# A change to a kernel

A Trainium2 kernel in raw Bass. Each change is traced through the code before it is run; then its result is given, and at the end why.

## The inputs

From the reference program:

~~~python
D_MODEL = 1024
BATCH = 1
SEQ = 512
DEPTH = 2
CHUNK = 64
N_B_LAYERS = DEPTH // 2
N_A_LAYERS = DEPTH - N_B_LAYERS
SSM_EXPAND = 2
SSM_D_INNER = SSM_EXPAND * D_MODEL
SSM_HEAD_DIM = 64
SSM_HEADS = SSM_D_INNER // SSM_HEAD_DIM
SSM_GROUPS = 8
SSM_HEADS_PER_GROUP = SSM_HEADS // SSM_GROUPS
SSM_STATE = 128
SSM_CONV = 4
SSM_CONV_DIM = SSM_D_INNER + 2 * SSM_GROUPS * SSM_STATE
SSM_IN_DIM = 2 * SSM_D_INNER + 2 * SSM_GROUPS * SSM_STATE + SSM_HEADS
SSD_CHUNK = CHUNK
DT_MIN = 0.001
DT_MAX = 0.1
DIFF_HEAD_DIM = 64
DIFF_V_DIM = 2 * DIFF_HEAD_DIM
DIFF_HEADS = D_MODEL // DIFF_V_DIM
DIFF_WIDTH = DIFF_HEADS * DIFF_V_DIM
KV_DIM = DIFF_HEADS * 2 * DIFF_HEAD_DIM + DIFF_WIDTH
Q_BLOCK = 128
ALIBI_MAX_EXP = 8.0
EPS = 1e-5
DEPTH_2 = 1
N_META = 16
D_MIX = D_MODEL
D_POOL = D_MIX // 4
POOL_WINDOWS = (2, 4, 8, 16)
POOL_GROUPS = len(POOL_WINDOWS)
POOL_GW = D_POOL // POOL_GROUPS
D_CONV = D_MIX // 4
CONV_K = 31
D_RNN = D_MIX - D_POOL - D_CONV
RG_HEADS = 8
def setup_inputs(seed=0):
    out = dict(first_inputs(seed))
    for name, value in second_inputs(seed + 1).items():
        if name != "x":
            out[name + "_2"] = value
    return out
def setup_inputs(seed=0):
    import zlib
    import numpy as np
    out = dict(_drawn_inputs(seed))
    spreads = {}
    factors = {'a_conv_b': 4.003,
     'kv_norm_g': 2.69,
     'b_norm_g': 2.713,
     'b_sub_g': 3.797,
     'convb_dw_b_2': 5.932,
     'convb_ln_g_2': 3.73,
     'convb_ln_b_2': 8.0,
     'rg_b_a_2': 62.382,
     'rg_b_x_2': 36.152}
    for name, (base, spread) in spreads.items():
        noise = np.random.default_rng([zlib.crc32(name.encode()), seed]).standard_normal(out[name].shape)
        drawn = base * np.exp(spread * noise) if base else spread * noise
        out[name] = __import__('jax').numpy.asarray(drawn.astype(out[name].dtype))
    for name, factor in factors.items():
        out[name] = (out[name] * factor).astype(out[name].dtype)
    return out
~~~

## The kernel

This version passes the check below. Parts that the changes do not touch are left out, as marked.

~~~python
import math
from contextlib import ExitStack
import concourse.bass as bass
from concourse import mybir
ALU = mybir.AluOpType
ACT = mybir.ActivationFunctionType
AX = mybir.AxisListType
F32 = mybir.dt.float32
F32R = mybir.dt.float32r
P = 128
D = 1024
KT = D // P
SEQ = 512
META = 16
T2 = SEQ + META
HALF2 = T2 // 2
NT = SEQ // P
GROUPS = 8
HPG = 4
DINNER = 2048
CONV_DIM = 4096
# ... lines 22 to 24 left out
DW_K = 31
POOL_PAD = 16
U_DT = 0
U_MAMBA = 1
U_WOUT = U_MAMBA + 6 * GROUPS
U_ATT = U_WOUT + 16
U_BOUT = U_ATT + 4 * HEADS
U_IN2 = U_BOUT + 8
# ... lines 33 to 36 left out
M_MAMBA = 1
# ... lines 38 to 43 left out
C_GROUP = 0
GW = 24
C_ANORM = C_GROUP + GW * GROUPS
C_KVN = C_ANORM + 8
C_BN = C_KVN + 8
C_FIN = C_BN + 8
# ... lines 50 to 57 stand in the diff
C_LNG = C_DWB + 2
C_LNB = C_LNG + 2
C_RGW = C_LNB + 2
# ... lines 61 to 65 left out
K_ID = 0
# ... lines 67 to 71 left out
class Lin:
    def __init__(self, c, k=0, reg=None):
        self.c, self.k, self.reg = c, k, reg
    def __add__(self, n):
        return Lin(self.c + n, self.k, self.reg)
    def __sub__(self, n):
        return self + (-n)
    def __mul__(self, n):
        return Lin(self.c * n, self.k * n, self.reg)
    @property
    def half(self):
        assert self.k % 2 == 0
        return Lin(self.c // 2, self.k // 2, self.reg)
    @property
    def par(self):
        assert self.k % 2 == 0
        return self.c % 2
    @property
    def v(self):
        return self.c if self.reg is None or self.k == 0 else self.reg * self.k + self.c
class Steps:
# ... lines 93 to 101 left out
    def mark(self, ins):
        self(ins)
        self.wait()
# ... lines 105 to 114 left out
def build(nc, t):
    with ExitStack() as ctx:
        def sb(name, shape, dt=F32):
            return ctx.enter_context(nc.sbuf_tensor(name, shape, dt))
# ... lines 119 to 121 left out
        a_hi = sb("a_hi", [P, KT, T2], F32R)
        a_lo = sb("a_lo", [P, KT, T2], F32R)
# ... lines 124 to 126 left out
        rt = sb("rt", [P, T2])
        par = sb("par", [P, NPAR])
# ... lines 129 to 137 left out
        bnag = sb("bnag", [P, NT, 2])
        cst = sb("cst", [P, 3])
        stat = sb("stat", [P, 96])
        psum = ctx.enter_context(nc.psum_tensor("psum", [P, 8, 512], F32))
# ... lines 142 to 145 left out
        def place(*shape, at=None):
            at = top[0] if at is None else at
            n = math.prod(shape)
            top[0] = at + n
            assert top[0] <= ARENA, top[0]
            v = arena[:, at:at + n]
            if len(shape) == 2:
                v = v.rearrange("p (a b) -> p a b", a=shape[0])
            if len(shape) == 3:
                v = v.rearrange("p (a b c) -> p a b c", a=shape[0], b=shape[1])
            return v
        one, eps1, eps2 = cst[:, 0:1], cst[:, 1:2], cst[:, 2:3]
        ident = con[:, K_ID:K_ID + P]
        causal = con[:, K_CAUSAL:K_CAUSAL + P]
        decay_in = place(HPG, NT, P, at=0)
        MIX = top[0]
# ... lines 162 to 174 left out
        gun = place(2, SEQ)
        tok = place(3, NT, 32)
        gsq = place(2, SEQ, at=MIX)
# ... lines 178 to 184 stand in the diff
        ssq2 = place(T2)
        asc = place(2 * P * 10, at=0)
        awt = place(10, P)
        aq = place(2, SEQ, at=KT * T2)
# ... lines 189 to 216 left out
        ft = place(SEQ, at=6 * T2)
        fs = place(SEQ)
        osb = place(NT, D)
        gout = place(D)
        S = {}
        for name in (
# ... lines 223 to 230 stand in the diff
            "sq_ready ss_ready nst_ready ah_ready al_ready nsd_ready nrs_ready nrb_ready nrt_ready bh_ready bl_ready "
            "sc_ready scs_ready mx_ready ex_ready w_ready wt_tp wt_ready vt_tp vt_ready sg_ready o_ready osd_ready "
            "on_ready ont_ready og_ready oh_ready ol_ready "
# ... lines 234 to 241 left out
        def bank(i):
            return psum[:, i, :]
# ... lines 244 to 251 left out
        def stat_at(c, n=NT, rows=P):
            return stat[0:rows, c:c + n]
        X_SUM, X_SD, X_RS = 0, 4, 8
# ... lines 255 to 261 left out
        def _(sp):
            def load(u, w, k0, col):
                if u.reg is not None or u.c >= 2:
# ... lines 265 to 280 stand in the diff
                group(Lin(3, 2, i))
            for k in range(2):
                for m in range(4):
                    load(Lin(U_WOUT + 4 * k + m), t["a_w_out"], k * KT, Lin(m * P))
            with sp.Fori(0, 2) as i:
# ... lines 286 to 295 left out
            for half in range(2):
                for p in range(4):
                    u = Lin(U_BOUT + 4 * half + p)
                    sp.wait_ge(S["lo_ready"], u.c - 1)
# ... lines 300 to 302 left out
            for n, c in enumerate(IN2_TILES):
                if n >= 12:
                    sp.wait_ge(S["unit_done"], U_IN2 + n - 1)
# ... lines 306 to 326 left out
            for n in range(16):
                u = Lin(U_LAST + n)
                sp.wait_ge(S["lo_ready"], u.c - 1)
# ... lines 330 to 332 left out
            for i in range(NT):
                for f, ready in ((0, "left_done"), (1, "out_done")):
                    sp.wait_ge(S[ready], i + 1)
                    sp.dma_start(t["out"][P * i:P * i + P, SEQ * f:SEQ * f + SEQ],
                                 osb[:, i, SEQ * f:SEQ * f + SEQ]).then_inc(S[f"out{f}"], 16)
            for f in range(2):
                sp.wait_ge(S[f"out{f}"], 16 * NT)
        @block.gpsimd
        def _(pool):
            pool.dma_start(par[:, C_ANORM:C_KVN], t["params"][:, C_ANORM:C_KVN]).then_inc(S["anorm_in"], 16)
# ... lines 343 to 349 stand in the diff
            pool.wait_ge(S["acs_out"], 16)
            pool.wait_ge(S["xsum_ready"], NT)
            pool.wait_ge(S["x_tp"], KT)
            def spread(g):
                pool.dma_start(decay_in.rearrange("p h c l -> p (h c l)"),
                               t["acs"][ds((g * HPG).v, HPG), :].rearrange("h l -> (h l)").partition_broadcast(P)
                               ).then_inc(S["ab_in"], 16)
            def exponents(s):
# ... lines 358 to 361 left out
                nc.gpsimd.tensor_tensor(mix, decay_in, gacs.rearrange("p (c h) -> p h c", h=HPG).unsqueeze(3)
                                        .to_broadcast([P, HPG, NT, P]), ALU.subtract).then_inc(S["seg_ready"], 1)
# ... lines 364 to 368 left out
            pool.wait_ge(S["tok_ready"], 1)
# ... lines 370 to 388 left out
        def _(pe):
            mm, tp = nc.tensor.matmul, nc.tensor.transpose
            def tile_of(u, m, xh, xl, wide, k0=0, first=True, last=True, ks=range(KT), ready=None,
                        begin=None, end=None, lo="lo_ready"):
                begin = ks[0] == 0 if begin is None else begin
                end = ks[-1] == KT - 1 if end is None else end
                if first and begin and (m.reg is not None or m.c >= 2):
                    pe.wait_ge(S["acc_read"], (m - 1).v)
                pe.wait_ge(S[lo], 1 if lo == "half_lo" else (u + 1).v)
                if wide:
                    outs = [(psum[:, 2 * m.par + a, 0:HALF2], HALF2 * a, HALF2) for a in range(2)]
                else:
                    outs = [(acc(m), 0, SEQ)]
                for i, k in enumerate(ks):
                    if ready is not None:
                        pe.wait_ge(S[ready[0]], ready[1] + i)
                    for n, (wv, xv) in enumerate(((w_hi, xh), (w_hi, xl), (w_lo, xh))):
                        for out, c0, cn in outs:
                            ins = mm(out, wv[:, u.par, k, :], xv[:, k0 + k, c0:c0 + cn],
                                     start=(first and begin and i == 0 and n == 0),
                                     stop=(last and end and i == len(ks) - 1 and n == 2), skip_group_check=True)
                if end:
                    ins.then_inc(S["unit_done"], 1)
            def sums(out, v, tiles, ready):
                for i, (c0, cn) in enumerate(tiles):
                    ins = mm(out[0:cn, i:i + 1], v[:, c0:c0 + cn], one, start=True, stop=True,
                             skip_group_check=True)
                ins.then_inc(ready, 1)
            def spread(out, col, tiles, ready):
                for i, (c0, cn) in enumerate(tiles):
                    ins = tp(out[:, c0:c0 + cn], col[0:cn, i:i + 1].to_broadcast([cn, P]), ident[0:cn, 0:cn])
                ins.then_inc(ready, 1)
# ... lines 421 to 429 stand in the diff
                    if k % 2 == 0:
                        pe.wait_ge(S[f"x_in{k // 2}"], 16)
                    if k >= 6:
                        pe.wait_ge(S["x_lo"], k - 5)
                        pe.wait_ge(S["x_cpv" if k == 6 else "x_cpa"], 1)
# ... lines 435 to 459 stand in the diff
                    pe.wait_ge(S["u_ready"], s.v)
                for c in range(NT):
                    for j in range(2):
                        ins = tp(bank(4 + c // 2)[:, 256 * (c % 2) + P * j:256 * (c % 2) + P * j + P],
                                 sx[:, 2 + j, P * c:P * c + P], ident)
# ... lines 465 to 499 left out
            def group(g):
                u, m, s = g * 6 + U_MAMBA, g * 6 + M_MAMBA, g - 1
                tile_of(u, m, a_hi, a_lo, False)
                ssd_turn(s)
                tile_of(u + 1, m + 1, a_hi, a_lo, False)
                ssd_states(s)
                tile_of(u + 2, m + 2, a_hi, a_lo, False)
                ssd_y(s)
                tile_of(u + 3, m + 3, a_hi, a_lo, False)
                tile_of(u + 4, m + 4, a_hi, a_lo, False)
                group_sums(s)
                tile_of(u + 5, m + 5, a_hi, a_lo, False, ks=range(6))
                group_spread(s)
                tile_of(u + 5, m + 5, a_hi, a_lo, False, ks=range(6, KT))
            def first_group(j):
                tile_of(Lin(U_MAMBA + j), Lin(M_MAMBA + j), a_hi, a_lo, False)
            def turn_steps(v, at, ready=None):
                for c in range(NT):
                    ins = tp(bank(6)[:, at + 32 * c:at + 32 * c + 32], v[96:128, P * c:P * c + P],
# ... lines 519 to 528 stand in the diff
            pe.wait_ge(S["x_cpa"], 4)
            pe.wait_ge(S["tab_in"], 16)
            for c in range(NT):
                ins = mm(bank(7)[96:128, P * c:P * c + P], tok[:, 1, c, :], causal, start=True, stop=True,
                         skip_group_check=True)
            ins.then_inc(S["dt_cum"], 1)
            first_group(4)
            first_group(5)
            pe.wait_ge(S["dt_endexp"], 1)
            turn_steps(dts[6], 0)
            turn_steps(dts[7], P, "dt_tp")
# ... lines 540 to 548 left out
            def wout_first(j, k, ks=range(KT)):
                u = Lin(U_WOUT + 4 * k + j)
                pe.wait_ge(S["lo_ready"], (u + 1).v)
                for n in ks:
                    for i, (wv, xv) in enumerate(((w_hi, b_hi), (w_hi, b_lo), (w_lo, b_hi))):
                        ins = mm(bank((1, 0, 2, 3)[j]), wv[:, u.par, n, :], xv[:, k * KT + n, 0:SEQ],
                                 start=(k == 0 and n == 0 and i == 0), stop=(k == 1 and n == KT - 1 and i == 2),
                                 skip_group_check=True)
# ... lines 557 to 613 left out
            def head(n, attend=True, finish=True):
                u, m, s, f = n * 4 + U_ATT, n * 4 + M_ATT, n - 1, n - 2
                first = n.reg is None and n.c == 0
                def proj(j, ks=range(KT)):
                    tile_of(u + j, m + j, *((a_hi, a_lo) if j < 2 else (b_hi, b_lo)), False, ks=ks,
                            ready={0: ("al_ready", 1), 2: ("bl_ready", 1)}.get(j) if first else None)
# ... lines 620 to 713 left out
            for k in range(KT):
                ins = mm(bank(5)[0:META, 0:1], sqm[:, k, :], one, start=(k == 0), stop=(k == KT - 1),
                         skip_group_check=True)
# ... lines 717 to 722 left out
            def in2_gate(n, ks=range(KT)):
                u, m = Lin(U_IN2 + n), Lin(M_IN2 + n)
                if ks[0] == 0:
                    pe.wait_ge(S["acc_read"], (m - 1).v)
                    pe.wait_ge(S["hi_ready"], (u + 1).v)
                for k in ks:
                    ins = mm(bank(2 * m.par), w_raw[:, u.par, k, :], h[:, k, META:T2],
                             start=(k == 0), stop=(k == KT - 1), skip_group_check=True)
                if ks[-1] == KT - 1:
                    ins.then_inc(S["unit_done"], 1)
# ... lines 733 to 765 left out
            in2_gate(12)
            pe.wait_ge(S["dw_ready"], 2)
            pe.wait_ge(S["acc_read"], M_IN2 + 10)
            for i, (c0, cn) in enumerate(TOKENS1):
                for j in range(2):
# ... lines 771 to 784 stand in the diff
                    ins = mm(bank(6 + j), pwt[:, k, j, :], dwo[:, k, 0:SEQ],
                             start=(k == 0), stop=(k == 1), skip_group_check=True)
            ins.then_inc(S["pwm_ready"], 1)
# ... lines 788 to 795 left out
            pe.wait_ge(S["acc_read"], m.c - 1)
            pe.wait_ge(S["hi_ready"], u.c + 1)
# ... lines 798 to 804 left out
            ins.then_inc(S["unit_done"], 1)
# ... lines 806 to 869 left out
        def _(act):
            own = Steps(act, S["act_own"])
            ac = nc.scalar.activation
            def hi(u):
                act.wait_ge(S[f"raw{u.par}"], (u.half * 16 + 16).v)
                if u.reg is not None or u.c >= 2:
                    act.wait_ge(S["unit_done"], (u - 1).v)
                ac(w_hi[:, u.par, :, :], w_raw[:, u.par, :, :], ACT.Copy).then_inc(S["hi_ready"], 1)
            def whole(u):
                act.wait_ge(S[f"raw{u.par}"], (u.half * 16 + 16).v)
                for k in range(KT):
                    ins = ac(w_raw[:, u.par, k, :], w_raw[:, u.par, k, :], ACT.Copy, scale=gfm[:, k:k + 1])
                ins.then_inc(S["hi_ready"], 1)
            def root(out, in_, eps, scale, ready):
                ac(out, in_, ACT.Sqrt, scale=scale, bias=eps[0:out.shape[0], :]).then_inc(ready, 1)
            def turned_high(ks):
                for k in ks:
                    act.wait_ge(S["x_tp"], k + 1)
                    ac(a_hi[:, k, 0:SEQ], bank(2 + k % 6), ACT.Copy,
                       scale=par[:, C_ANORM + k:C_ANORM + k + 1]).then_inc(S["x_hi"], 1)
            def turned_copies(ks):
                for k in ks:
                    act.wait_ge(S["x_lo"], k + 1)
                    ac(h[:, k, META:T2], bank(2 + k % 6), ACT.Copy).then_inc(S["x_cpa"], 1)
            def token_squares(i):
                ac(b_hi[:, 2 * i:2 * i + 2, 0:SEQ], x_tok[:, i, :].rearrange("p (a b) -> p a b", a=2), ACT.Square,
                   accum_out=stat[:, X_SUM + i:X_SUM + i + 1]).then_inc(S["xsum_ready"], 1)
            act.wait_ge(S["consts_set"], 5)
# ... lines 898 to 921 stand in the diff
                act.wait_ge(S["acc_read"], (g * 6 + (M_MAMBA + j + 1)).v)
                ac(conv[:, j % 2, :], pre[:, 3:3 + SEQ], ACT.Identity, scale=gconv[:, 5 * j + 3:5 * j + 4],
                   bias=gconv[:, 5 * j + 4:5 * j + 5]).then_inc(S["tap_ready"], 1)
            def silu(g, j):
# ... lines 926 to 928 left out
                else:
                    act.wait_ge(S["acc_read"], (g * 6 + (M_MAMBA + j + 1)).v)
# ... lines 931 to 942 left out
            def token_decays(s):
                for r in range(HPG):
                    rows = slice(64 * (r % 2), 64 * (r % 2) + 64)
# ... lines 946 to 958 left out
            def group(g):
                u, s = g * 6 + U_MAMBA, g - 1
                hi(u + 2)
                first_tap(g, 0)
                decays(s)
                hi(u + 3)
                first_tap(g, 1)
                token_decays(s)
                silu(g, 0)
                hi(u + 4)
                first_tap(g, 2)
                act.wait_ge(S["y_ready"], (s + 1).v)
                silu(g, 1)
                hi(u + 5)
                output_squares(s)
                first_tap(g, 3)
                silu(g, 2)
                hi(u + 6)
                silu(g, 3)
                silu(g, 4)
                group_root(s)
                output_high(s)
                hi(u + 7)
                silu(g, 5)
            g, u = Lin(0), Lin(U_MAMBA)
            hi(u + 2)
            first_tap(g, 0)
# ... lines 986 to 993 stand in the diff
            hi(u + 4)
            first_tap(g, 2)
            silu(g, 2)
            hi(u + 5)
            first_tap(g, 3)
            act.wait_ge(S["dt_acs"], 2)
            ac(dts[7][96:128, :], dts[7][96:128, :], ACT.Exp).then_inc(S["dt_endexp"], 1)
# ... lines 1001 to 1004 left out
            act.wait_ge(S["dt_tp"], 1)
            ac(tok[:, 0, :, :].rearrange("p b c -> p (b c)"), bank(6)[:, 0:P], ACT.Copy).then_inc(S["tok_ready"], 1)
# ... lines 1007 to 1013 left out
            def wout_tile(m, j, prep=True):
# ... lines 1015 to 1017 left out
                act.wait_ge(S["acc_read"], (m + (M_WOUT + 1)).v)
# ... lines 1019 to 1044 left out
            act.wait_ge(S["unit_done"], U_WOUT + 14)
# ... lines 1046 to 1048 left out
            root(stat_at(N_SD), bank(7)[:, 0:NT], eps1, 1.0 / D, S["nsd_ready"])
            act.wait_ge(S["nrb_ready"], 1)
            ac(rt[:, 0:SEQ], bank(6), ACT.Copy).then_inc(S["nrt_ready"], 1)
            b_operand(range(4, KT))
            act.wait_ge(S["lam_sum"], 1)
# ... lines 1054 to 1059 stand in the diff
                act.wait_ge(S["mx_ready"], (s * NT + (q + 1)).v)
                own.mark(ac(stat_at(A_NB + 2 * q, 2), stat_at(A_MX + 2 * q, 2), ACT.Copy, scale=-0.125))
                for i in range(2):
# ... lines 1063 to 1180 left out
            def first_tap_long(j):
                act.wait_ge(S["acc_read"], M_IN2 + 2 * j + 2)
                at = C_DWW + DW_K * j + DW_K - 1
                ac(dwo[:, j, :], cu[:, j, DW_K - 1 + META:DW_K - 1 + T2], ACT.Identity, scale=par[:, at:at + 1],
                   bias=par[:, C_DWB + j:C_DWB + j + 1]).then_inc(S["tap0_ready"], 1)
            def first_tap_short(j):
                act.wait_ge(S["acc_read"], M_IN2 + 5 + j)
                at = C_RGW + 4 * j + 3
# ... lines 1189 to 1286 left out
            for n in (10, 11):
                act.wait_ge(S["unit_done"], U_LAST + 8)
                for i in (2 * n - 20, 2 * n - 19):
                    ac(osb[:, i, SEQ:D], bank(4 + i), ACT.Square, accum_out=stat_at(O_LEFT + i, 1)).then_inc(S["left_sq"], 1)
# ... lines 1291 to 1301 left out
        def _(dve):
            own = Steps(dve, S["dve_own"])
            tt, ts, stt, cp = (nc.vector.tensor_tensor, nc.vector.tensor_scalar, nc.vector.scalar_tensor_tensor,
# ... lines 1305 to 1307 left out
            def lo(u):
                dve.wait_ge(S["hi_ready"], (u + 1).v)
                tt(w_lo[:, u.par, :, :], w_raw[:, u.par, :, :], f32(w_hi[:, u.par, :, :]), ALU.subtract
# ... lines 1311 to 1317 stand in the diff
                own.mark(tt(z, e, w, ALU.mult))
                own.mark(tt(z2, z, z, ALU.mult))
                own.mark(ts(out, z2, 1.0 / (2 * LOG1P_TERMS + 1), None, ALU.mult))
# ... lines 1321 to 1323 left out
            def log1p_end(z, mx, out):
                own.mark(stt(out, out, 1.0, z, ALU.add, ALU.mult))
                own.mark(stt(out, out, 2.0, mx, ALU.mult, ALU.add))
            nc.vector.memset(rt[:, 0:P + 256], 0.0).then_inc(S["warm_set"], 1)
            nc.vector.memset(stat[:, :], 1.0).then_inc(S["consts_set"], 1)
            nc.vector.memset(pre[:, 0:3], 0.0).then_inc(S["consts_set"], 1)
# ... lines 1330 to 1335 stand in the diff
                    dve.wait_ge(S["x_hi"], k + 1)
                    stt(a_lo[:, k, 0:SEQ], bank(2 + k % 6), par[:, C_ANORM + k:C_ANORM + k + 1],
                        f32(a_hi[:, k, 0:SEQ]), ALU.mult, ALU.subtract).then_inc(S["x_lo"], 1)
            def turned_copies(ks):
                for k in ks:
                    dve.wait_ge(S["x_tp"], k + 1)
                    cp(h[:, k, META:T2], bank(2 + k % 6)).then_inc(S["x_cpv"], 1)
# ... lines 1343 to 1370 stand in the diff
                    own(cp(gconv[:, :], par[:, ds((g * GW + C_GROUP).v, 20)]))
                dve.wait_ge(S["unit_done"], (g * 6 + (U_MAMBA + j + 1)).v)
                if j < 4:
                    if g.reg is not None or g.c + j > 0:
                        dve.wait_ge(S["pre_silu"], (g * 4 + j).v)
                    tt(pre[:, 3:3 + SEQ], acc(m), rt[:, 0:SEQ], ALU.mult).then_inc(S["acc_read"], 1)
                    return
                dve.wait_ge(S["silu_done"], (n - 1).v)
                tt(conv[:, j % 2, :], acc(m), rt[:, 0:SEQ], ALU.mult).then_inc(S["acc_read"], 1)
            def taps_of(g, j):
                c = conv[:, j % 2, :]
                w = [gconv[:, 5 * j + k:5 * j + k + 1] for k in range(3)]
                dve.wait_ge(S["tap_ready"], (g * 4 + (j + 1)).v)
                own.mark(stt(c, pre[:, 2:2 + SEQ], w[2], c, ALU.mult, ALU.add))
                own.mark(stt(c, pre[:, 1:1 + SEQ], w[1], c, ALU.mult, ALU.add))
                stt(c, pre[:, 0:SEQ], w[0], c, ALU.mult, ALU.add).then_inc(S["pre_silu"], 1)
            g, u = Lin(0), Lin(U_MAMBA)
            evacuate_in(g, 0)
            lo(u + 2)
# ... lines 1390 to 1400 stand in the diff
            log1p_terms(z2, step, range(LOG1P_TERMS - 1, 0, -1))
            own.mark(stt(step, step, 1.0, z, ALU.add, ALU.mult))
            stt(step, step, 2.0, pos, ALU.mult, ALU.add).then_inc(S["dt_tok"], 1)
# ... lines 1404 to 1406 left out
            dve.wait_ge(S["dt_cum"], 1)
            ts(d[6], bank(7)[rows, :], stat[rows, EA:EA + 1], -1.0, ALU.mult, ALU.mult).then_inc(S["dt_acs"], 1)
            dve.wait_ge(S["dt_acs"], 1)
# ... lines 1410 to 1412 left out
            ins.then_inc(S["dt_acs"], 1)
# ... lines 1414 to 1418 left out
            dve.wait_ge(S["dt_tp"], 1)
            dve.wait_ge(S["tok_ready"], 1)
            tt(tok[:, 2, :, :].rearrange("p b c -> p (b c)"), bank(6)[:, P:2 * P], step, ALU.mult
               ).then_inc(S["dt_tok"], 1)
            dve.wait_ge(S["dt_tok"], 2)
# ... lines 1424 to 1480 left out
            def group(g):
                u, s = g * 6 + U_MAMBA, g - 1
                group_columns(s)
                evacuate_in(g, 0)
                lo(u + 2)
                taps_of(g, 0)
                weigh_x(s)
                evacuate_in(g, 1)
                lo(u + 3)
                weigh_pairs(s)
                states(s)
                taps_of(g, 1)
                evacuate_in(g, 2)
                lo(u + 4)
                taps_of(g, 2)
                output(s)
                evacuate_in(g, 3)
                lo(u + 5)
                taps_of(g, 3)
                evacuate_in(g, 4)
                lo(u + 6)
                norm(s)
                normed(s)
                evacuate_in(g, 5)
                lo(u + 7)
                output_low(s)
# ... lines 1507 to 1561 left out
            def evacuate(n, j):
                dve.wait_ge(S["unit_done"], (n * 4 + (U_ATT + j + 1)).v)
                if n.reg is not None or n.c > 0:
                    if j == 1:
                        dve.wait_ge(S["vt_tp"], n.v)
                    if j == 3:
                        dve.wait_ge(S["sg_ready"], n.v)
                dst = (ak[:, n.par, :], afm, aq[:, n.par, :], agt)[j]
                tt(dst, acc(n * 4 + (M_ATT + j)), rt[:, 0:SEQ], ALU.mult).then_inc(S["acc_read"], 1)
            def biased(s, q):
                n, at = P * (q + 1), P * q * (q + 1)
# ... lines 1573 to 1580 left out
            def weigh(s, q):
                n, at = P * (q + 1), P * q * (q + 1)
# ... lines 1583 to 1714 left out
            own.mark(nc.vector.reciprocal(stat_at(N_R2, 5), stat_at(N_SD, 5)))
            tt(stat_at(N_R2), stat_at(N_R2), stat_at(N_RS), ALU.mult).then_inc(S["nrs_ready"], 1)
            own(nc.vector.memset(cu[:, :, 0:DW_K - 1], 0.0))
            own(nc.vector.memset(cxp[:, 0:3], 0.0))
# ... lines 1719 to 1726 stand in the diff
                j, k = taps.pop(0)
                src = cu[:, j, DW_K - 1 - k + META:DW_K - 1 - k + T2]
                at = C_DWW + DW_K * j + DW_K - 1 - k
                if k == 1:
                    dve.wait_ge(S["tap0_ready"], j + 1)
                else:
                    own.upto(last[j])
                ins = stt(dwo[:, j, :], src, par[:, at:at + 1], dwo[:, j, :], ALU.mult, ALU.add)
                if k == DW_K - 1:
                    ins.then_inc(S["dw_ready"], 1)
                else:
                    own(ins)
                    last[j] = own.n
            def short_conv(j):
                c = xc[:, j, :]
                for k in (2, 1, 0):
# ... lines 1743 to 1748 left out
                    at = C_RGW + 4 * j + k
# ... lines 1750 to 1811 left out
            def layer_norm_shift():
                dve.wait_ge(S["ln_sd"], 1)
                own.mark(nc.vector.reciprocal(stat_at(N_RS), stat_at(N_SD)))
                stt(stat_at(N_R2), bnag[:, :, 0], -1.0, stat_at(N_RS), ALU.mult, ALU.mult).then_inc(S["ln_shift"], 1)
            def evacuate(n):
                dve.wait_ge(S["unit_done"], U_IN2 + n + 1)
                if n in (1, 3):
                    tt(halves(cu[:, n // 2, DW_K - 1:DW_K - 1 + T2]), acc2(Lin(M_IN2 + n)), halves(bvt), ALU.mult
                       ).then_inc(S["acc_read"], 1)
                elif n < 10:
                    if n < 4:
                        dst = bgt
                    elif n < 8:
                        if n > 4:
                            dve.wait_ge(S["xc_ready"], n - 4)
                        dst = cxp[:, 3:3 + T2]
                    else:
                        dst = plp[:, n - 8, POOL_PAD:POOL_PAD + T2]
                    tt(halves(dst), acc2(Lin(M_IN2 + n)), halves(rr), ALU.mult).then_inc(S["acc_read"], 1)
                else:
                    tt(cg[:, n - 10, META:T2], bank(2 * Lin(M_IN2 + n).par), rr[:, META:T2], ALU.mult
                       ).then_inc(S["acc_read"], 1)
# ... lines 1834 to 1860 stand in the diff
            layer_norm_sums()
            one_minus_a2(2)
# ... lines 1863 to 1872 stand in the diff
            for i, k in enumerate((2, 3, 0, 1)):
                dve.wait_ge(S["yh_ready"], KT + 1 + i)
                tt(b_lo[:, k, 0:SEQ], yf[k], f32(b_hi[:, k, 0:SEQ]), ALU.subtract).then_inc(S["yl_ready"], 1)
            rnn_low(0)
            rnn_low(1)
            def out2_tile(m):
                own.mark(stt(row(h, m, META, T2), row(h, m, META, T2), par[:, ds((m + C_FIN).v, 1)],
                             rt[:, META:T2], ALU.mult, ALU.mult))
                dve.wait_ge(S["unit_done"], (m + (U_OUT2 + 1)).v)
                hm = row(h, m, META, T2)
                tt(hm, hm, acc(m + M_OUT2), ALU.add).then_inc(S["acc_read"], 1)
                if m.reg is None and m.c == 0:
                    u = Lin(U_OUT2 + 2)
                    for i, (hi, ready) in enumerate((("half_hi", "half_lo"), ("hi_ready", "lo_ready"))):
                        dve.wait_ge(S[hi], u.c + 1 if i else 1)
                        tt(w_lo[:, u.par, 4 * i:4 * i + 4, :], w_raw[:, u.par, 4 * i:4 * i + 4, :],
                           f32(w_hi[:, u.par, 4 * i:4 * i + 4, :]), ALU.subtract).then_inc(S[ready], 1)
# ... lines 1890 to 1893 left out
                stt(row(a_lo, m, 0, SEQ), row(h, m, META, T2), par[:, ds((m + C_MLP).v, 1)],
                    f32(row(a_hi, m, 0, SEQ)), ALU.mult, ALU.subtract).then_inc(S["al_ready"], 1)
# ... lines 1896 to 1956 left out
def ssd_cols(g):
    return [g * P + 2 * DINNER, g * P + (2 * DINNER + D), g * 256 + DINNER, g * 256 + (DINNER + P),
            g * 256, g * 256 + P]
# ... lines 1960 to 1968 left out
def constants():
# ... lines 1970 to 1975 left out
    for t in range(2):
        for half in range(2):
            w = windows[half, t]
            rows = slice(64 * half, 64 * half + 64)
# ... lines 1980 to 1989 left out
def kernel(**inputs):
# ... lines 1991 to 1994 left out
    par = np.zeros((P, NPAR), np.float32)
# ... lines 1996 to 2005 left out
    for at, name in ((C_ANORM, "a_norm_g"), (C_KVN, "kv_norm_g"), (C_BN, "b_norm_g"), (C_FIN, "final_norm_g"),
                     (C_MIX, "mix_norm_g_2"), (C_MLP, "mlp_norm_g_2"), (C_SUBG, "b_sub_g"), (C_PSC, "pool_scale_2"),
                     (C_DWB, "convb_dw_b_2"), (C_LNG, "convb_ln_g_2"), (C_LNB, "convb_ln_b_2"),
# ... lines 2009 to 2015 stand in the diff
    for j in range(4):
        par[:, C_RGW + 4 * j:C_RGW + 4 * j + 4] = x["rg_conv_w_2"][0][:, P * j:P * j + P].T
    bd = np.zeros((P, 10, P), np.float32)
    for at, name, n in ((0, "pool_w_2", 4), (2, "rg_w_a_2", 8), (6, "rg_w_x_2", 8)):
        for k in range(n):
            o = 64 * (k % 2)
            bd[o:o + 64, at + k // 2, o:o + 64] = x[name][0][k]
    arrays = {
# ... lines 2024 to 2030 stand in the diff
    nc = bacc.Bacc("TRN2", target_bir_lowering=False, num_devices=1)
    t = {k: nc.dram_tensor(k, v.shape, F32, kind="ExternalInput").ap() for k, v in arrays.items()}
    t["acs"] = nc.dram_tensor("acs", (32, SEQ), F32, kind="Internal").ap()
    t["out"] = nc.dram_tensor("out", (SEQ, D), F32, kind="ExternalOutput").ap()
# ... lines 2035 to 2037 left out
~~~

## The check

Each version is built for the chip and then run in the instruction-level simulator with its race detector on. The run must end, and the outputs must be finite and agree with the reference within bounds. A version can fail by a data race, a semaphore race, a deadlock, NaN or inf, wrong values, a read of memory that it has not written, or a refusal by the build. The simulator fills memory that was never written with NaN and refuses most reads of bytes that still belong to an earlier tile. The race detector takes semaphore waits and drains, with what follows from them, as order. Queue order serves between TensorE's matmuls and transposes, except in the row-tile case below; on another engine it does not order a compute instruction's write after an earlier compute instruction's read, whatever the distance. It also counts as data races, when nothing orders them, two engines on one PSUM bank and 32-partition quadrant, reads included; two matmuls from different row tiles of one tiling mode into one bank and quadrant; and two Pool instructions in which different Q7 cores both read or both write the same 16 partitions, the cores being counted from each operand's start partition. A wait on an engine's compute instruction covers its earlier compute instructions. Most reads of SBUF or PSUM bytes last written under another tensor's name are refused, padding included.

## Change 1, to the kernel above

~~~diff
--- before.py
+++ after.py
@@ -50,8 +50,7 @@
 C_MIX = C_FIN + 8
 C_MLP = C_MIX + 8
 C_SUBG = C_MLP + 8
-C_DTB = C_SUBG + 1
-C_ALOG = C_DTB + 1
+C_ALOG = C_SUBG + 1
 C_PSC = C_ALOG + 1
 C_DWW = C_PSC + 2
 C_DWB = C_DWW + 2 * DW_K
@@ -178,7 +177,9 @@
         yoff = place(2, SEQ - P, at=MIX)
         x_tok = place(NT, D, at=0)
         dts = [place(SEQ, at=DTS + SEQ * i) for i in range(8)]
-        meta_tok = place(D, at=MIX + 4 * SEQ)
+        wdt = dts[5][:, 0:KT * 32].rearrange("p (a b) -> p a b", a=KT)
+        dtb = dts[5][:, KT * 32:KT * 32 + 32]
+        dtr = dts[5][:, KT * 32 + 32:KT * 32 + 32 + P]
         sq = place(2, T2, at=0)
         sq2 = place(2, T2)
         ssq = place(T2)
@@ -223,8 +224,8 @@
             "anorm_in par_in con_in tab_in x_in0 x_in1 x_in2 x_in3 meta_in lam_in dist_in bd_in pw_in raw0 raw1 ab_in acs_out gout_in out0 out1 "
             "hi_ready lo_ready unit_done acc_read part_done "
             "act_own dve_own pool_own seg_ready relu_done "
-            "consts_set warm_set x_tp x_hi x_lo x_cpv x_cpa meta_tp meta_cp xsum_ready xsd_ready rs_ready rb_ready rt_ready "
-            "dt_pre dt_x dt_exp dt_tok dt_cum dt_acs dt_endexp dt_tp tok_ready gt_ready tap_ready "
+            "consts_set warm_set x_tp x_hi x_lo x_cpv x_cpa dtw_ready xsum_ready xsd_ready rs_ready rb_ready rt_ready "
+            "dt_done dt_pre dt_x dt_row dt_exp dt_tok dt_cum dt_acs dt_endexp dt_tp tok_ready gt_ready tap_ready "
             "pre_silu silu_done mexp_ready dec_ready e_ready tpx_ready cb_ready bt_ready xw_ready m_ready "
             "st_ready s_ready y_ready u_ready gsq_ready gadd_ready gst_ready gsd_ready grs_ready grb_ready un_ready uh_ready "
             "ul_ready "
@@ -265,16 +266,19 @@
                     sp.wait_ge(S["lo_ready"], (u - 1).v)
                 src = w.rearrange("(k p) m -> p k m", p=P)[:, k0:k0 + KT, ds(col.v, P)]
                 sp.dma_start(w_raw[:, u.par, :, :], src).then_inc(S[f"raw{u.par}"], 16)
-            def group(g):
-                for j, c in enumerate(ssd_cols(g)):
+            def group(g, j0=0):
+                for j, c in list(enumerate(ssd_cols(g)))[j0:]:
                     load(g * 6 + (U_MAMBA + j), t["a_w_in"], 0, c)
             sp.dma_start(ident, t["consts"][:, K_ID:K_ID + P]).then_inc(S["con_in"], 16)
             for i in range(4):
+                if i == 1:
+                    load(Lin(U_MAMBA), t["a_w_in"], 0, ssd_cols(Lin(0))[0])
                 if i == 2:
-                    load(Lin(U_DT), t["a_w_in"], 0, Lin(DINNER + CONV_DIM + 32 - P))
+                    sp.dma_start(wdt, t["w_dt"]).then_inc(S["raw0"], 16)
                 sp.dma_start(x_tok[:, :, 256 * i:256 * i + 256], t["x"].rearrange("(t p) d -> p t d", p=P)
                              [:, :, 256 * i:256 * i + 256]).then_inc(S[f"x_in{i}"], 16)
-            group(Lin(0))
+            sp.wait_ge(S["raw0"], 16)
+            group(Lin(0), 1)
             group(Lin(1))
             with sp.Fori(0, 3) as i:
                 group(Lin(2, 2, i))
@@ -343,7 +347,8 @@
             pool.wait_ge(S["x_in3"], 16)
             for c0, c1 in ((0, C_ANORM), (C_KVN, NPAR)):
                 pool.dma_start(par[:, c0:c1], t["params"][:, c0:c1]).then_inc(S["par_in"], 16)
-            pool.dma_start(meta_tok[0:META, :], t["meta_tokens_2"]).then_inc(S["meta_in"], 16)
+            pool.dma_start(dtb, t["a_dt_bias"].partition_broadcast(P)).then_inc(S["par_in"], 16)
+            pool.dma_start(h[:, :, 0:META], t["meta_t"]).then_inc(S["meta_in"], 16)
             pool.dma_start(con[:, K_CAUSAL:NCONST], t["consts"][:, K_CAUSAL:NCONST]).then_inc(S["tab_in"], 16)
             pool.wait_ge(S["dt_acs"], 1)
             pool.dma_start(t["acs"], dts[6][96:128, :]).then_inc(S["acs_out"], 16)
@@ -421,9 +426,11 @@
             TOKENS1 = TOKENS2[:NT]
             def warm(n):
                 for _ in range(n):
-                    mm(bank(1)[:, 0:256], rt[:, 0:P], rt[:, P:P + 256], start=True, stop=True, skip_group_check=True)
+                    ins = mm(bank(1)[:, 0:256], rt[:, 0:P], rt[:, P:P + 256], start=True, stop=True,
+                             skip_group_check=True)
+                return ins
             pe.wait_ge(S["warm_set"], 1)
-            warm(4)
+            warm(4).then_inc(S["unit_done"], 1)
             pe.wait_ge(S["con_in"], 16)
             def turn_x(ks):
                 for k in ks:
@@ -435,25 +442,30 @@
                     for i in range(NT):
                         ins = tp(bank(2 + k % 6)[:, P * i:P * i + P], x_tok[:, i, P * k:P * k + P], ident)
                     ins.then_inc(S["x_tp"], 1)
+            def dt_products():
+                pe.wait_ge(S["x_cpa"], 2)
+                for k in range(KT):
+                    pe.wait_ge(S["x_cpa" if k % 2 else "x_cpv"], k // 2 + 1)
+                    c = slice(32 * (k % 4), 32 * (k % 4) + 32)
+                    ins = mm(bank(5)[c, :], wdt[:, k, :], h[:, k, META:T2], start=k < 4, stop=k >= 4,
+                             skip_group_check=True)
+                ins.then_inc(S["dt_done"], 1)
             for k in (0, 2, 4):
                 turn_x((k, k + 1))
                 if k < 4:
                     warm(1)
-            tile_of(Lin(U_DT), Lin(0), a_hi, a_lo, False, ks=range(4), ready=("x_lo", 1))
+            u, m = Lin(U_MAMBA), Lin(M_MAMBA)
+            tile_of(u, m, a_hi, a_lo, False, ks=range(4), ready=("x_lo", 1))
             turn_x(range(6, KT))
-            tile_of(Lin(U_DT), Lin(0), a_hi, a_lo, False, ks=range(4, KT), ready=("x_lo", 5))
-            u, m = Lin(U_MAMBA), Lin(M_MAMBA)
+            tile_of(u, m, a_hi, a_lo, False, ks=range(4, KT), ready=("x_lo", 5))
+            u, m = u + 1, m + 1
             tile_of(u, m, a_hi, a_lo, False, ks=range(3))
-            pe.wait_ge(S["meta_in"], 16)
-            pe.wait_ge(S["x_cpv"], 3)
-            for k in range(KT):
-                ins = tp(bank(6)[:, META * k:META * k + META], meta_tok[0:META, P * k:P * k + P],
-                         ident[0:META, 0:META])
-            ins.then_inc(S["meta_tp"], 1)
-            tile_of(u, m, a_hi, a_lo, False, ks=range(3, 5))
+            pe.wait_ge(S["dtw_ready"], 1)
+            dt_products()
+            tile_of(u, m, a_hi, a_lo, False, ks=range(3, 6))
             pe.wait_ge(S["rs_ready"], 1)
             spread(bank(4), stat_at(X_RS), TOKENS1, S["rb_ready"])
-            tile_of(u, m, a_hi, a_lo, False, ks=range(5, KT))
+            tile_of(u, m, a_hi, a_lo, False, ks=range(6, KT))
             def ssd_turn(s):
                 pe.wait_ge(S["silu_done"], (s * 6 + 4).v)
                 if s.reg is not None or s.c > 0:
@@ -519,10 +531,10 @@
                              con[96:128, K_ID + 96:K_ID + 128])
                 if ready:
                     ins.then_inc(S[ready], 1)
-            first_group(1)
             pe.wait_ge(S["dt_pre"], 1)
-            pe.wait_ge(S["meta_cp"], 1)
-            turn_steps(dts[0], 0, "dt_x")
+            for c in range(NT):
+                ins = tp(bank(6)[:, P * c:P * c + P], dts[0][:, P * c:P * c + P], ident)
+            ins.then_inc(S["dt_x"], 1)
             first_group(2)
             first_group(3)
             pe.wait_ge(S["dt_tok"], 1)
@@ -771,14 +783,14 @@
                     ins = tp(bank(1 + 2 * (i // 2))[:, 256 * (i % 2) + P * j:256 * (i % 2) + P * j + P],
                              dwo[:, j, c0:c0 + cn], ident)
             ins.then_inc(S["ln_tp"], 1)
-            in2_gate(13, range(4))
+            in2_gate(13, range(6))
             pe.wait_ge(S["ln_ready"], 1)
             pe.wait_ge(S["rga_ready"], 4)
             for j in range(2):
                 for i, (c0, cn) in enumerate(TOKENS1):
                     ins = tp(bank(4 + j)[:, c0:c0 + cn], lnt[:, i, P * j:P * j + P], ident)
             ins.then_inc(S["lnb_tp"], 1)
-            in2_gate(13, range(4, KT))
+            in2_gate(13, range(6, KT))
             pe.wait_ge(S["cs_ready"], 2)
             for j in range(2):
                 for k in range(2):
@@ -898,24 +910,23 @@
             own(ac(stat_at(X_SD, 1), one, ACT.Sqrt))
             act.wait_ge(S["anorm_in"], 16)
             turned_high((0, 1))
-            hi(Lin(0))
+            hi(Lin(U_MAMBA))
             turned_copies((1,))
             turned_high((2, 3, 4, 5))
             for i in range(4):
                 act.wait_ge(S[f"x_in{i}"], 16)
             token_squares(0)
-            hi(Lin(1))
             turned_high((6, 7))
+            hi(Lin(U_MAMBA + 1))
+            turned_copies((3, 5, 7))
             for i in range(1, NT):
                 token_squares(i)
             act.wait_ge(S["xsum_ready"], NT)
             own.wait()
             root(stat_at(X_SD), stat_at(X_SUM), eps1, 1.0 / D, S["xsd_ready"])
-            hi(Lin(2))
-            act.wait_ge(S["par_in"], 32)
+            act.wait_ge(S["par_in"], 48)
             act.wait_ge(S["rb_ready"], 1)
             ac(rt[:, 0:SEQ], bank(4), ACT.Copy).then_inc(S["rt_ready"], 1)
-            turned_copies((3, 5, 7))
             def first_tap(g, j):
                 if g.reg is not None or g.c > 0 or j > 1:
                     act.wait_ge(S["silu_done"], (g * 6 + (j - 1)).v)
@@ -986,8 +997,8 @@
             silu(g, 0)
             hi(u + 3)
             first_tap(g, 1)
-            act.wait_ge(S["dt_x"], 1)
-            own.mark(ac(dts[1][:, 0:P], bank(6)[:, 0:P], ACT.Abs))
+            act.wait_ge(S["dt_row"], 1)
+            own.mark(ac(dts[1][:, 0:P], dtr, ACT.Abs))
             ac(dts[1][:, 0:P], dts[1][:, 0:P], ACT.Exp, scale=-1.0).then_inc(S["dt_exp"], 1)
             ac(stat[96:128, EA:EA + 1], par[96:128, C_ALOG:C_ALOG + 1], ACT.Exp).then_inc(S["dt_exp"], 1)
             silu(g, 1)
@@ -1054,6 +1065,7 @@
             ac(stat_at(LAMS, 2), stat_at(LAMS, 2), ACT.Exp).then_inc(S["lam_exp"], 1)
             own.mark(ac(spl[:, 0, :], par[:, C_LAM:C_LAM + 4], ACT.Abs))
             ac(spl[:, 0, :], spl[:, 0, :], ACT.Exp, scale=-1.0).then_inc(S["sp_exp"], 1)
+            act.wait_ge(S["meta_in"], 16)
             ac(sqm, h[:, :, 0:META], ACT.Square).then_inc(S["meta_sq"], 1)
             def exps(s, q):
                 n = P * (q + 1)
@@ -1311,7 +1323,7 @@
                    ).then_inc(S["lo_ready"], 1)
             def whole(u):
                 dve.wait_ge(S["hi_ready"], (u + 1).v)
-                nc.vector.memset(bnag[:, 0, 0:1], 0.0).then_inc(S["lo_ready"], 1)
+                nc.vector.memset(bnag[:, u.c % NT, 0:1], 0.0).then_inc(S["lo_ready"], 1)
             def log1p_start(e, w, z, z2, out):
                 own.mark(ts(w, e, 2.0, None, ALU.add))
                 own.mark(nc.vector.reciprocal(w, w))
@@ -1330,6 +1342,9 @@
             nc.vector.memset(one, 1.0).then_inc(S["consts_set"], 1)
             nc.vector.memset(eps1, EPS1).then_inc(S["consts_set"], 1)
             nc.vector.memset(eps2, EPS2).then_inc(S["consts_set"], 1)
+            nc.vector.memset(bnag[:, 0, 0:1], 0.0).then_inc(S["hi_ready"], 1)
+            nc.vector.memset(bnag[:, 1, 0:1], 0.0).then_inc(S["lo_ready"], 1)
+            nc.vector.memset(bnag[:, 2, 0:1], 0.0).then_inc(S["acc_read"], 1)
             dve.wait_ge(S["anorm_in"], 16)
             def turned_low(ks):
                 for k in ks:
@@ -1343,28 +1358,33 @@
             turned_low((0,))
             turned_copies((0,))
             turned_low((1,))
-            lo(Lin(0))
-            turned_low((2, 3, 4, 5))
-            lo(Lin(1))
-            turned_low((6, 7))
-            turned_copies((2, 4, 6))
-            dve.wait_ge(S["par_in"], 32)
+            lo(Lin(U_MAMBA))
+            turned_low(range(2, KT))
+            dve.wait_ge(S["raw0"], 16)
+            tt(wdt, wdt, par[:, C_ANORM:C_ANORM + KT].unsqueeze(2).to_broadcast([P, KT, 32]), ALU.mult
+               ).then_inc(S["dtw_ready"], 1)
+            turned_copies((2, 4))
+            lo(Lin(U_MAMBA + 1))
+            turned_copies((6,))
+            dve.wait_ge(S["par_in"], 48)
             dve.wait_ge(S["tab_in"], 16)
+            dve.wait_ge(S["meta_in"], 16)
             own(tt(gfm[:, :], par[:, C_FIN:C_FIN + KT], par[:, C_MIX:C_MIX + KT], ALU.mult))
             own(ts(spl[:, 5, 0:1], par[:, C_SUBG:C_SUBG + 1], 1.0 - LAMBDA_INIT, None, ALU.mult))
             dve.wait_ge(S["xsd_ready"], 1)
             nc.vector.reciprocal(stat_at(X_RS), stat_at(X_SD)).then_inc(S["rs_ready"], 1)
-            dve.wait_ge(S["meta_tp"], 1)
-            cp(h[:, :, 0:META], bank(6)[:, 0:KT * META].rearrange("p (a b) -> p a b", a=KT)
-               ).then_inc(S["meta_cp"], 1)
             rows = slice(96, 128)
             d = [v[rows, :] for v in dts]
-            lo(Lin(2))
+            dve.wait_ge(S["dt_done"], 1)
+            cp(dts[0], bank(5)).then_inc(S["dt_pre"], 1)
             dve.wait_ge(S["rt_ready"], 1)
-            dve.wait_ge(S["unit_done"], 1)
-            tt(d[0], psum[rows, 0, :], rt[rows, 0:SEQ], ALU.mult).then_inc(S["acc_read"], 1)
-            dve.wait_ge(S["acc_read"], 1)
-            ts(d[0], d[0], par[rows, C_DTB:C_DTB + 1], None, ALU.add).then_inc(S["dt_pre"], 1)
+            def time_steps():
+                steps = dtr.rearrange("p (t f) -> p t f", t=NT)
+                dve.wait_ge(S["dt_x"], 1)
+                own.mark(nc.vector.tensor_reduce(steps, bank(6).rearrange("p (t c f) -> p t f c", t=NT, c=4),
+                                                 AX.X, ALU.add))
+                own.mark(tt(steps, steps, stat_at(X_RS).unsqueeze(2).to_broadcast([P, NT, 32]), ALU.mult))
+                tt(steps, steps, dtb.unsqueeze(1).to_broadcast([P, NT, 32]), ALU.add).then_inc(S["dt_row"], 1)
             def evacuate_in(g, j):
                 n, m = g * 6 + j, g * 6 + (M_MAMBA + j)
                 if j == 0:
@@ -1390,11 +1410,12 @@
             taps_of(g, 0)
             evacuate_in(g, 1)
             lo(u + 3)
+            time_steps()
             e, pos, z, z2 = (dts[i][:, 0:P] for i in (1, 2, 3, 4))
             step = tok[:, 1, :, :].rearrange("p b c -> p (b c)")
             taps_of(g, 1)
             dve.wait_ge(S["dt_exp"], 2)
-            own(ts(pos, bank(6)[:, 0:P], 0.0, None, ALU.max))
+            own(ts(pos, dtr, 0.0, None, ALU.max))
             log1p_start(e, z, z, z2, step)
             evacuate_in(g, 2)
             lo(u + 4)
@@ -1719,8 +1740,8 @@
             own(nc.vector.memset(plp[:, :, 0:POOL_PAD], 0.0))
             own.wait()
             dve.wait_ge(S["rr_ready"], 2)
-            taps = ([(0, k) for k in range(1, 8)] + [(1, k) for k in range(1, 4)]
-                    + [(j, k + 8 - 4 * j) for k in range(23) for j in range(2)] + [(1, k) for k in range(27, DW_K)])
+            taps = ([(0, k) for k in range(1, 12)] + [(1, k) for k in range(1, 4)]
+                    + [(j, k + 12 - 8 * j) for k in range(19) for j in range(2)] + [(1, k) for k in range(23, DW_K)])
             assert sorted(taps) == [(j, k) for j in range(2) for k in range(1, DW_K)], taps
             last = [0, 0]
             def long_tap():
@@ -1834,27 +1855,32 @@
             def gated(j):
                 dve.wait_ge(S["bg_ready"], j + 1)
                 own.mark(tt(bvt, bgt, rr, ALU.mult))
-            TAPS = {1: 2, 2: 5, 3: 3, 4: 1, 5: 1, 6: 1, 7: 1, 8: 8, 9: 10, 10: 16}
+            def long_taps(n):
+                for _ in range(n):
+                    long_tap()
+            TAPS = {1: 4, 2: 5, 3: 3, 4: 1, 5: 1, 6: 1, 7: 1, 8: 5, 9: 10, 10: 12}
             for n in range(11):
                 evacuate(n)
+                if n == 2:
+                    long_taps(2)
                 if 1 <= n < 8:
                     lo(Lin(U_IN2 + n + 2))
-                if n >= 8:
-                    whole(Lin(U_IN2 + n + 2))
                 if n == 0:
                     gated(0)
                     dve.wait_ge(S["rr_ready"], 3)
                 if 4 <= n < 8:
                     short_conv(n - 4)
                 if n == 8:
+                    long_taps(3)
                     one_minus_a2(0)
                     one_minus_a2(1)
-                for _ in range(TAPS.get(n, 0)):
-                    long_tap()
+                long_taps(TAPS.get(n, 0))
                 if n == 2:
                     gated(1)
                 if n == 8:
                     scans(0)
+                if n >= 8:
+                    whole(Lin(U_IN2 + n + 2))
             evacuate(11)
             whole(Lin(U_IN2 + 13))
             evacuate(12)
@@ -1863,10 +1889,10 @@
             one_minus_a2(3)
             layer_norm_shift()
             window_means()
+            evacuate(13)
             dve.wait_ge(S["hi_ready"], U_OUT2 + 1)
             nc.vector.memset(stat[:, DEC + 1:DEC + 2], 0.0).then_inc(S["lo_ready"], 1)
             scans(2)
-            evacuate(13)
             for j in range(4):
                 rnn_out(j)
             lo(Lin(U_OUT2 + 1))
@@ -2009,7 +2035,6 @@
                      (C_RGB, "rg_conv_b_2"), (C_BA, "rg_b_a_2"), (C_BX, "rg_b_x_2"), (C_LAM, "rg_lambda_2")):
         v = x[name].reshape(-1, P).T
         par[:, at:at + v.shape[1]] = v
-    par[96:, C_DTB] = x["a_dt_bias"][0]
     par[96:, C_ALOG] = x["a_a_log"][0]
     for j in range(2):
         par[:, C_DWW + DW_K * j:C_DWW + DW_K * j + DW_K] = x["convb_dw_w_2"][0][:, P * j:P * j + P].T
@@ -2024,7 +2049,8 @@
         "x": x["x"][0], "a_w_in": x["a_w_in"][0], "a_w_out": x["a_w_out"][0], "w_kv": x["w_kv"],
         "b_w_in": x["b_w_in"][0], "b_w_out": x["b_w_out"][0], "w_in_2": x["w_in_2"][0], "w_out_2": x["w_out_2"][0],
         "w_up_2": x["w_up_2"][0], "w_down_2": x["w_down_2"][0], "b_lambda": x["b_lambda"],
-        "meta_tokens_2": x["meta_tokens_2"], "convb_pw_w_2": x["convb_pw_w_2"][0],
+        "meta_t": x["meta_tokens_2"].T.reshape(KT, P, META).transpose(1, 0, 2), "a_dt_bias": x["a_dt_bias"],
+        "w_dt": x["a_w_in"][0][:, DINNER + CONV_DIM:].reshape(KT, P, 32).transpose(1, 0, 2), "convb_pw_w_2": x["convb_pw_w_2"][0],
         "final_norm_g_2": x["final_norm_g_2"], "params": par, "blockdiag": bd, "consts": constants(), "dist": distances(),
     }
     arrays = {k: np.ascontiguousarray(v) for k, v in arrays.items()}
~~~

### Trace

1. The diff in order.
- C_DTB goes; meta_tok goes; wdt, dtb and dtr are laid inside dts[5].
- Semaphores: meta_tp and meta_cp go; dtw_ready, dt_done and dt_row come.
- SP: load(1) is issued at i == 1, wdt on raw0 at i == 2, then a wait on raw0 and group(0) from j = 1.
- Pool: dtb on par_in, meta_t straight into h on meta_in.
- PE: warm(4) increments unit_done; dt_products writes bank 5; units 1 and 2 move into the prelude; whole 128x128 transposes go to bank 6; in2_gate(13) is split at 6.
- ACT: order of hi and copies, par_in 48, Abs from dtr, a meta_in wait.
- DVE: three memsets on hi_ready, lo_ready and acc_read; wdt scaling; time_steps; taps, whole() and evacuate(13) move.
- Host: meta_t, a_dt_bias and w_dt arrays.

2. Sizes: wdt is 8*32 = 256 columns, dtb 256..287, dtr 288..415, under SEQ = 512. They are disjoint. DTS and the other arena offsets are in omitted lines, so overlap of dts[5] with x_tok cannot be computed. The printed users of dts are 0, 1 to 4, 6 and 7; none is 5.

3. Do the replacement increments keep the counts? Unit 0 used to give one each of hi_ready, lo_ready, acc_read, unit_done and 16 on raw0. Now memsets give 1, 1, 1, warm gives 1, and wdt gives 16. hi(1) brings hi_ready to 2, and lo(1) waits for 2. hi(2) waits raw0 >= 32 and unit_done >= 1, then gives 3. evacuate_in(0,0) waits unit_done >= 2 and brings acc_read to 2, which first_tap(0,0) wants. A middle group, g = 1, j = 0, waits unit_done >= 8; seven Mamba units follow the warm count, so it matches.

4. Can hi_ready reach 2 by two ACT increments, without the DVE one? hi(2) stands behind turned_high((6,7)), which needs x_tp = 7, and PE gives that after x_lo >= 1, a DVE instruction later than the memset. The wait for 2 therefore takes exactly the memset and hi(1), in whatever order they land.

5. raw0's first two DMAs are wdt and load(2). The Trainium skill's DMA page warns that two DMAs in flight on one semaphore can fill each other's count. SP executes `sp.wait_ge(S["raw0"], 16)` before `group(Lin(0), 1)`, so load(2) is issued only after wdt has landed. DVE's wait for 16 is then exact. load(2) also waits lo_ready >= 1, given by the memset. par_in now carries three DMAs, and the printed waits are for the full 48.

6. Prelude for a cycle. PE tile 1, ks 0..3, waits lo_ready 2 and x_lo 1..4. DVE gives those from x_hi 1..4, which ACT gives without needing PE beyond x_tp. PE then turns k = 6, 7, ACT highs them, and DVE finishes turned_low. Tile 2 waits lo_ready 3, from lo(2), after ACT hi(2). PE then waits dtw_ready, x_cpa 2 and onward to x_cpa 4, x_cpv 4. copies(6) is after lo(2) on DVE, and hi(2) is before copies 3, 5, 7 on ACT. Nothing there waits on dt_done. It drains.

7. PSUM. dt_products writes bank 5, last filled by k = 3. Its readers are ACT high(3), DVE low(3) and ACT copy(3); x_cpa >= 2 covers the copy, and copy(3) waited on x_lo >= 4. Bank 4 for spread was k = 2: rs_ready follows DVE copies 2 and 4. Bank 6 was k = 4; dt_pre follows copy(4). Bank 7 waits x_cpa 4. Bank 1 is shared by warm and tile m = 1, both TensorE and in order, provided acc(1) is bank 1.

8. Accumulation in bank 5: k = 0..3 start in quadrants 0..3, k = 4..7 add to the same quadrants. The PSUM page of the Trainium skill says the start flag clears only the quadrants written, so the four groups do not disturb one another. The row tile is full in all eight.

9. Values. Quadrant q holds k = q and q + 4 for 32 heads. Transposing token block t gives bank 6 columns 128t + 32c + f; the reduction over c gives steps[t, f]. wdt carries a_norm gain, h holds unscaled x, X_RS is per token [P, NT], and the bias is added last. The column order 32t + f equals the old one. The host slice starts at 2048 + 4096 = 6144, 32 columns.

10. Reads on DVE of its own results: inside time_steps each is own.mark. X_RS was covered by rt_ready, which follows rs_ready through PE and ACT. dtr is read by `ts(pos, dtr, ...)` after dt_exp 2, which ACT gives after dt_row. The next write into bank 6, turn_steps, follows dt_tok.

11. h[:, :, 0:META] comes by DMA. ACT's Square waits meta_in, DVE waits it in the prelude, and Pool issues it before it waits dt_acs. Removing meta_tp leaves no printed waiter.

12. Is the dtb operand accepted? a_dt_bias is (1, 32), so the broadcast may be [P, 1, 32] against [P, 32]. The element counts and order agree; how the builder treats the unit dimension is not printed.

13. Taps: (0, 1..11), (1, 1..3), 19 pairs giving 0: 12..30 and 1: 4..22, then 1: 23..30, all 60 once. Before n = 3 exactly 4 + 2 + 5 = 11 run, all channel 0; the first of channel 1 comes after evacuate(3). Totals: old TAPS 48, new 43 + 2 + 3 = 48.

14. whole(10) now follows scans(0). load(12) needs lo_ready of whole(10); the ops feeding scans(0) would need ACT to stand behind raw of unit 12 for a cycle. That ACT order is omitted, as is the one for evacuate(13) before scans(2). PE finishes gate 13 after ln_ready, whose ln_shift is already given. bnag slots cleared by whole() precede layer_norm_sums.

15. Forecast: no printed line leads to a failure. The riskiest new access is the bank 5 product, closed by `pe.wait_ge(S["x_cpa"], 2)`; next is raw0, closed by SP's wait. The residue is the hidden arena offsets, the unit dimension and the late ACT order. A pass is expected.

Verdict before the run: it passes the check (chance of passing: 73 in 100).

### Result

The version passed the check.

## Why change 1 passed

A near version read memory that it had not written, or went out of bounds:

~~~text
RuntimeError: Attempt to read data for sbuf tensor rt (id: 14) accessed memory that's partially uninitialized
~~~

From that version to this one:

~~~diff
--- before.py
+++ after.py
@@ -1378,4 +1378,5 @@
             dve.wait_ge(S["dt_done"], 1)
             cp(dts[0], bank(5)).then_inc(S["dt_pre"], 1)
+            dve.wait_ge(S["rt_ready"], 1)
             def time_steps():
                 steps = dtr.rearrange("p (t f) -> p t f", t=NT)
~~~

The change deletes the DVE read `tt(d[0], psum[rows, 0, :], rt[rows, 0:SEQ], ALU.mult)` but keeps `dve.wait_ge(S["rt_ready"], 1)`, which then looks spare. It is not. DVE's next read of rt is in `evacuate_in(g, 0)`, and that otherwise waits for `unit_done` >= 2 only: one from `warm(4)`, one from the first Mamba tile. PE finishes both before it waits `rs_ready` and issues the spread. ACT's `ac(rt[:, 0:SEQ], bank(4), ACT.Copy)` comes after that spread, so `unit_done` says nothing about rt.

Without the wait, DVE can multiply by rt before ACT fills it. By then only `nc.vector.memset(rt[:, 0:P + 256], 0.0)` has written it: columns 0 to 383. Columns 384 to 511 of the 512 read are untouched, which fits "partially uninitialized" for tensor rt. The message does not name the reader; `evacuate_in(g, 0)` is the likely one.

The deciding rule comes from the code: a semaphore covers only what its incrementer follows. The kernel before the change had the same wait. On a chip (not run), the missing order would let zeros and old bytes scale the tile.

The trace in hindsight. Step 1 misreads one move: the first `tile_of` on `Lin(U_MAMBA)`, unit 1, already stood in the prelude, and only unit 2 moves in from `first_group(1)`. The prelude walk in steps 3 to 9 carried the pass, but the access the near version shows as fragile was never examined: rt read by `evacuate_in(g, 0)`. Step 10 names `rt_ready` only as cover for X_RS, and step 15 ranks bank 5 and raw0 as riskiest, omitting rt. Steps 2, 7 and 14 rested partly on left-out lines (arena offsets, `acc(1)`, late ACT order), and step 12 left the unit dimension of `dtb` open. The result settles these for this build and the simulator.

To carry over. When a change deletes the consumer beside a wait or moves a tile ahead of a scale's computation, list every later reader of the scale buffer on that engine and check which wait still covers its full column range, since an earlier partial memset does not.
